# Start-up reordering (input and weight loads, layer-norm transposes interleaved with the first projections, PE warm-keeping) and output stores spread over two DMA queues

A Trainium2 kernel in Tile, reviewed for correctness before it was run.

## The reference

~~~python
import math
import jax, jax.numpy as jnp
from jax import lax
import numpy as np
D_MODEL = 1024
BATCH = 1
SEQ = 256
DEPTH = 1
D_MIX = D_MODEL
N_MIXERS = 4
D_BRANCH = D_MIX // N_MIXERS
HEAD_DIM = 64
N_HEADS_BRANCH = D_BRANCH // HEAD_DIM
SSM_STATE = 64
SSM_GROUPS = 2
SSM_CONV = 4
SSM_CHUNK = 128
SSM_XBC = D_BRANCH + 2 * SSM_GROUPS * SSM_STATE
HGRN_CHUNK = 64
RET_CHUNK = 128
MOBA_BLOCK = 256
MOBA_TOPK = 3
MOBA_QBLOCK = 128
LN_EPS = 1e-5
RMS_EPS = 1e-6
DEEPNORM_ALPHA = (2.0 * DEPTH) ** 0.25
DEEPNORM_BETA = (8.0 * DEPTH) ** -0.25
SPLIT_SIZES = (D_BRANCH, SSM_XBC, N_HEADS_BRANCH,
               D_BRANCH, D_BRANCH, D_BRANCH, D_BRANCH,
               D_BRANCH, D_BRANCH, D_BRANCH, D_BRANCH,
               D_BRANCH, D_BRANCH, D_BRANCH, D_BRANCH)
N_IN = sum(SPLIT_SIZES)
kernel_name = "hymba_ssd_hgrn2_retnet_moba_deepnorm"
F32 = jnp.float32
def _layernorm(x, g, b):
    xf = x.astype(F32)
    mu = jnp.mean(xf, -1, keepdims=True)
    var = jnp.mean(jnp.square(xf - mu), -1, keepdims=True)
    return ((xf - mu) * lax.rsqrt(var + LN_EPS) * g + b).astype(x.dtype)
def _rms(x):
    xf = x.astype(F32)
    return xf * lax.rsqrt(jnp.mean(xf * xf, -1, keepdims=True) + RMS_EPS)
def _groupnorm(x):
    xf = x.astype(F32)
    mu = jnp.mean(xf, -1, keepdims=True)
    var = jnp.mean(jnp.square(xf - mu), -1, keepdims=True)
    return (xf - mu) * lax.rsqrt(var + LN_EPS)
def _segsum(a):
    T = a.shape[-1]
    rep = jnp.broadcast_to(a[..., :, None], a.shape + (T,))
    idx = jnp.arange(T)
    rep = jnp.where(idx[:, None] > idx[None, :], rep, 0.0)
    cs = jnp.cumsum(rep, axis=-2)
    return jnp.where(idx[:, None] >= idx[None, :], cs, -jnp.inf)
def _ssd(z, xbc_raw, dt_raw, conv_w, conv_b, dt_bias, a_log, d_skip, norm_w):
    Bsz, L, ch = xbc_raw.shape
    H, P, G, N, C = N_HEADS_BRANCH, HEAD_DIM, SSM_GROUPS, SSM_STATE, SSM_CHUNK
    nc = L // C
    xbc = lax.conv_general_dilated(xbc_raw, conv_w[:, None, :], window_strides=(1,),
                                   padding=((SSM_CONV - 1, 0),),
                                   dimension_numbers=('NWC', 'WIO', 'NWC'),
                                   feature_group_count=ch) + conv_b
    xbc = jax.nn.silu(xbc)
    xs, Bm, Cm = jnp.split(xbc, [D_BRANCH, D_BRANCH + G * N], axis=-1)
    xs = xs.reshape(Bsz, nc, C, H, P)
    Bm = jnp.repeat(Bm.reshape(Bsz, nc, C, G, N), H // G, axis=3)
    Cm = jnp.repeat(Cm.reshape(Bsz, nc, C, G, N), H // G, axis=3)
    dt = jax.nn.softplus(dt_raw.astype(F32) + dt_bias)
    A = -jnp.exp(a_log.astype(F32))
    dt4 = dt.reshape(Bsz, nc, C, H)
    a = (dt4 * A).transpose(0, 3, 1, 2)
    a_cum = jnp.cumsum(a, axis=-1)
    xdt = xs * dt4[..., None]
    Lmat = jnp.exp(_segsum(a))
    scores = jnp.einsum('bclhn,bcshn->bhcls', Cm, Bm) * Lmat
    y_diag = jnp.einsum('bhcls,bcshp->bclhp', scores, xdt)
    decay_states = jnp.exp(a_cum[..., -1:] - a_cum)
    states = jnp.einsum('bclhn,bhcl,bclhp->bchpn', Bm, decay_states, xdt)
    states = jnp.concatenate([jnp.zeros_like(states[:, :1]), states], axis=1)
    chunk_decay = jnp.exp(_segsum(jnp.pad(a_cum[..., -1], ((0, 0), (0, 0), (1, 0)))))
    new_states = jnp.einsum('bhzc,bchpn->bzhpn', chunk_decay, states)
    prev_states = new_states[:, :-1]
    y_off = jnp.einsum('bclhn,bchpn,bhcl->bclhp', Cm, prev_states, jnp.exp(a_cum))
    y = (y_diag + y_off + xs * d_skip[:, None]).reshape(Bsz, L, D_BRANCH)
    g = (y * jax.nn.silu(z.astype(F32))).reshape(Bsz, L, G, D_BRANCH // G)
    return _rms(g).reshape(Bsz, L, D_BRANCH) * norm_w
def _hgrn2(q, f_raw, i, gate, lb, norm_w):
    Bsz, L, _ = q.shape
    H, dk, C = N_HEADS_BRANCH, HEAD_DIM, HGRN_CHUNK
    nc = L // C
    lbf = lb.astype(F32)
    f = lbf + (1.0 - lbf) * jax.nn.sigmoid(f_raw.astype(F32))
    logf = jnp.log(f)
    k = 1.0 - f
    def chunks(t):
        return t.astype(F32).reshape(Bsz, nc, C, H, dk).transpose(1, 0, 3, 2, 4)
    qs, ks, vs, ls = chunks(q), chunks(k), chunks(i), chunks(logf)
    causal = jnp.tril(jnp.ones((C, C), dtype=bool))
    def step(S, inp):
        qc, kc, vc, lc = inp
        b = jnp.cumsum(lc, axis=2)
        o_inter = jnp.einsum('bhtd,bhdv->bhtv', qc * jnp.exp(b), S)
        diff = b[:, :, :, None, :] - b[:, :, None, :, :]
        diff = jnp.where(causal[None, None, :, :, None], diff, -jnp.inf)
        att = jnp.einsum('bhtd,bhsd,bhtsd->bhts', qc, kc, jnp.exp(diff))
        o_intra = jnp.einsum('bhts,bhsv->bhtv', att, vc)
        b_last = b[:, :, -1]
        S_new = jnp.exp(b_last)[..., None] * S + jnp.einsum(
            'bhsd,bhsv->bhdv', kc * jnp.exp(b_last[:, :, None] - b), vc)
        return S_new, o_inter + o_intra
    S0 = jnp.zeros((Bsz, H, dk, dk), F32)
    _, o = lax.scan(step, S0, (qs, ks, vs, ls))
    o = o.transpose(1, 0, 3, 2, 4).reshape(Bsz, L, H, dk)
    o = (_rms(o) * norm_w.reshape(H, dk)).reshape(Bsz, L, D_BRANCH)
    return o * jax.nn.silu(gate.astype(F32))
def _retention(q, k, v, gate):
    Bsz, L, _ = q.shape
    H, d, C = N_HEADS_BRANCH, HEAD_DIM, RET_CHUNK
    nc = L // C
    log_g = jnp.log(1.0 - 2.0 ** (-5.0 - jnp.arange(H, dtype=F32)))
    qh = q.astype(F32).reshape(Bsz, nc, C, H, d)
    kh = k.astype(F32).reshape(Bsz, nc, C, H, d) * (d ** -0.5)
    vh = v.astype(F32).reshape(Bsz, nc, C, H, d)
    pos = jnp.arange(C, dtype=F32)
    dist = pos[:, None] - pos[None, :]
    intra_decay = jnp.where(dist >= 0, jnp.exp(log_g[:, None, None] * jnp.maximum(dist, 0.0)), 0.0)
    scores = jnp.einsum('bclhd,bcshd->bchls', qh, kh) * intra_decay
    y_intra = jnp.einsum('bchls,bcshv->bclhv', scores, vh)
    k_decay = jnp.exp(log_g[:, None] * (C - 1.0 - pos)[None, :])
    U = jnp.einsum('bcshd,hs,bcshv->bchdv', kh, k_decay, vh)
    chunk_g = jnp.exp(log_g * C)[None, :, None, None]
    def step(R, u):
        return chunk_g * R + u, R
    _, R_prev = lax.scan(step, jnp.zeros((Bsz, H, d, d), F32), U.transpose(1, 0, 2, 3, 4))
    R_prev = R_prev.transpose(1, 0, 2, 3, 4)
    q_decay = jnp.exp(log_g[:, None] * (pos + 1.0)[None, :])
    y_inter = jnp.einsum('bclhd,hl,bchdv->bclhv', qh, q_decay, R_prev)
    y = _groupnorm((y_intra + y_inter).reshape(Bsz, L, H, d)).reshape(Bsz, L, D_BRANCH)
    return y * jax.nn.silu(gate.astype(F32))
def _moba(q, k, v, gate):
    Bsz, L, _ = q.shape
    H, d, S, Q = N_HEADS_BRANCH, HEAD_DIM, MOBA_BLOCK, MOBA_QBLOCK
    nb = -(-L // S)
    pad = nb * S - L
    def heads(t):
        t = jnp.pad(t, ((0, 0), (0, pad), (0, 0)))
        return t.reshape(Bsz, nb * S, H, d).transpose(0, 2, 1, 3)
    qh = heads(q) * (d ** -0.5)
    kh, vh = heads(k), heads(v)
    k_blocks = kh.reshape(Bsz, H, nb, S, d)
    v_blocks = vh.reshape(Bsz, H, nb, S, d)
    k_mean = jnp.mean(k_blocks, axis=3)
    n_sel = min(MOBA_TOPK, nb)
    slopes = 2.0 ** (-8.0 * jnp.arange(1, H + 1, dtype=F32) / H)
    bi = jnp.arange(Bsz)[:, None, None, None]
    hi = jnp.arange(H)[None, :, None, None]
    qb_per_kb = S // Q
    def one_block(qb):
        q0 = qb * Q
        own = qb // qb_per_kb
        qc = lax.dynamic_slice_in_dim(qh, q0, Q, axis=2)
        t_pos = q0 + jnp.arange(Q)
        gsc = jnp.einsum('bhqd,bhnd->bhqn', qc, k_mean).astype(F32)
        gsc = jnp.where(jnp.arange(nb) < own, gsc, -jnp.inf)
        _, sel = lax.top_k(gsc, n_sel)
        valid = jnp.arange(n_sel) < own
        ks = k_blocks[bi, hi, sel]
        vs = v_blocks[bi, hi, sel]
        s_sel = jnp.einsum('bhqd,bhqnsd->bhqns', qc, ks).astype(F32)
        s_pos = sel[..., None] * S + jnp.arange(S)
        rel_sel = (t_pos[:, None, None] - s_pos).astype(F32)
        s_sel = s_sel - slopes[:, None, None, None] * rel_sel
        s_sel = jnp.where(valid[:, None], s_sel, -jnp.inf)
        k_own = lax.dynamic_slice_in_dim(kh, own * S, S, axis=2)
        v_own = lax.dynamic_slice_in_dim(vh, own * S, S, axis=2)
        rel = (t_pos[:, None] - (own * S + jnp.arange(S))[None, :]).astype(F32)
        s_own = jnp.einsum('bhqd,bhsd->bhqs', qc, k_own).astype(F32)
        s_own = jnp.where(rel >= 0, s_own - slopes[:, None, None] * rel, -jnp.inf)
        scores = jnp.concatenate([s_sel.reshape(Bsz, H, Q, n_sel * S), s_own], axis=-1)
        p = jax.nn.softmax(scores, axis=-1)
        p_sel = p[..., :n_sel * S].reshape(Bsz, H, Q, n_sel, S)
        p_own = p[..., n_sel * S:]
        return (jnp.einsum('bhqns,bhqnsd->bhqd', p_sel, vs)
                + jnp.einsum('bhqs,bhsd->bhqd', p_own, v_own))
    outs = lax.map(one_block, jnp.arange(L // Q))
    o = outs.transpose(1, 0, 3, 2, 4).reshape(Bsz, L, D_BRANCH)
    return o * jax.nn.silu(gate.astype(F32))
def _layer(x, w_in, conv_w, conv_b, dt_bias, a_log, d_skip, ssd_norm_w, lb, hgrn_norm_w,
           w_out, ln_g, ln_b):
    proj = jnp.einsum('bld,dn->bln', x, w_in)
    idx = [int(v) for v in np.cumsum(SPLIT_SIZES)[:-1]]
    (s_z, s_xbc, s_dt, h_q, h_f, h_i, h_g, r_q, r_k, r_v, r_g,
     m_q, m_k, m_v, m_g) = jnp.split(proj, idx, axis=-1)
    y_ssd = _ssd(s_z, s_xbc, s_dt, conv_w, conv_b, dt_bias, a_log, d_skip, ssd_norm_w)
    y_hgrn = _hgrn2(h_q, h_f, h_i, h_g, lb, hgrn_norm_w)
    y_ret = _retention(r_q, r_k, r_v, r_g)
    y_moba = _moba(m_q, m_k, m_v, m_g)
    y_cat = jnp.concatenate([y_ssd, y_hgrn, y_ret, y_moba], axis=-1).astype(x.dtype)
    y = jnp.einsum('blm,md->bld', y_cat, w_out)
    return _layernorm(DEEPNORM_ALPHA * x + y, ln_g, ln_b)
def setup_inputs(seed: int = 0) -> dict:
    key = jax.random.key(seed)
    ks = jax.random.split(key, 16)
    offs = np.cumsum((0,) + SPLIT_SIZES)
    col_scale = np.ones((N_IN,), np.float32)
    col_scale[offs[1]:offs[1] + D_BRANCH] = DEEPNORM_BETA
    col_scale[offs[5]:offs[6]] = DEEPNORM_BETA
    col_scale[offs[9]:offs[10]] = DEEPNORM_BETA
    col_scale[offs[13]:offs[14]] = DEEPNORM_BETA
    w_in = (jax.random.normal(ks[3], (DEPTH, D_MODEL, N_IN), F32) * (D_MODEL ** -0.5)
            * jnp.asarray(col_scale))
    dt0 = jnp.exp(jax.random.uniform(ks[6], (DEPTH, N_HEADS_BRANCH), F32,
                                     math.log(1e-3), math.log(1e-1)))
    dt_bias = dt0 + jnp.log(-jnp.expm1(-dt0))
    a_log = jnp.log(jax.random.uniform(ks[7], (DEPTH, N_HEADS_BRANCH), F32, 1.0, 16.0))
    return {
        "x": jax.random.normal(ks[0], (BATCH, SEQ, D_MODEL), F32),
        "emb_ln_g": 1.0 + 0.02 * jax.random.normal(ks[1], (D_MODEL,), F32),
        "emb_ln_b": 0.02 * jax.random.normal(ks[2], (D_MODEL,), F32),
        "w_in": w_in,
        "ssd_conv_w": jax.random.normal(ks[4], (DEPTH, SSM_CONV, SSM_XBC), F32) * (SSM_CONV ** -0.5),
        "ssd_conv_b": 0.02 * jax.random.normal(ks[5], (DEPTH, SSM_XBC), F32),
        "ssd_dt_bias": dt_bias,
        "ssd_a_log": a_log,
        "ssd_d": 1.0 + 0.02 * jax.random.normal(ks[8], (DEPTH, N_HEADS_BRANCH), F32),
        "ssd_norm_w": 1.0 + 0.02 * jax.random.normal(ks[9], (DEPTH, D_BRANCH), F32),
        "hgrn_lb_logits": 0.1 * jax.random.normal(ks[10], (DEPTH, D_BRANCH), F32),
        "hgrn_norm_w": 1.0 + 0.02 * jax.random.normal(ks[11], (DEPTH, D_BRANCH), F32),
        "w_out": jax.random.normal(ks[12], (DEPTH, D_MIX, D_MODEL), F32) * (D_MIX ** -0.5) * DEEPNORM_BETA,
        "ln_g": 1.0 + 0.02 * jax.random.normal(ks[13], (DEPTH, D_MODEL), F32),
        "ln_b": 0.02 * jax.random.normal(ks[14], (DEPTH, D_MODEL), F32),
    }
def reference(x, emb_ln_g, emb_ln_b, w_in, ssd_conv_w, ssd_conv_b, ssd_dt_bias, ssd_a_log,
              ssd_d, ssd_norm_w, hgrn_lb_logits, hgrn_norm_w, w_out, ln_g, ln_b):
    lbs = jnp.cumsum(jax.nn.softmax(hgrn_lb_logits.astype(F32), axis=0), axis=0)
    lbs = lbs - lbs[0]
    h = _layernorm(x, emb_ln_g, emb_ln_b)
    for l in range(DEPTH):
        h = _layer(h, w_in[l], ssd_conv_w[l], ssd_conv_b[l], ssd_dt_bias[l], ssd_a_log[l],
                   ssd_d[l], ssd_norm_w[l], lbs[l], hgrn_norm_w[l], w_out[l], ln_g[l], ln_b[l])
    return h
_first_inputs = setup_inputs
def setup_inputs(seed=0):
    import zlib
    import numpy as np
    out = dict(_first_inputs(seed))
    spreads = {}
    factors = {'ssd_conv_b': 5.219,
     'ssd_d': 153.445,
     'ssd_norm_w': 119.053,
     'hgrn_norm_w': 200.0,
     'ln_g': 20.549,
     'ln_b': 21.546,
     'ssd_a_log': 22.672,
     'ssd_dt_bias': 8.0}
    for name, (base, spread) in spreads.items():
        noise = np.random.default_rng([zlib.crc32(name.encode()), seed]).standard_normal(out[name].shape)
        drawn = base * np.exp(spread * noise) if base else spread * noise
        out[name] = __import__('jax').numpy.asarray(drawn.astype(out[name].dtype))
    for name, factor in factors.items():
        out[name] = (out[name] * factor).astype(out[name].dtype)
    return out
_narrow_inputs = setup_inputs
def setup_inputs(seed=0):
    out = dict(_narrow_inputs(seed))
    wider = {'ssd_d': 5.11, 'ssd_norm_w': 4.54, 'hgrn_norm_w': 4.66, 'ln_g': 3.08, 'ln_b': 3.08}
    for name, times in wider.items():
        mean = out[name].mean()
        out[name] = (mean + times * (out[name] - mean)).astype(out[name].dtype)
    return out
_drawn_inputs = setup_inputs
def setup_inputs(seed=0):
    import zlib
    import numpy as np
    out = dict(_drawn_inputs(seed))
    spreads = {}
    factors = {'ssd_dt_bias': 8.0}
    for name, (base, spread) in spreads.items():
        noise = np.random.default_rng([zlib.crc32(name.encode()), seed]).standard_normal(out[name].shape)
        drawn = base * np.exp(spread * noise) if base else spread * noise
        out[name] = __import__('jax').numpy.asarray(drawn.astype(out[name].dtype))
    for name, factor in factors.items():
        out[name] = (out[name] * factor).astype(out[name].dtype)
    return out
~~~

## The kernel before

This version passed the check below.

Parts that the change does not touch are left out, as marked.

~~~python
import math
from contextlib import ExitStack
import numpy as np
import concourse.bass as bass
import concourse.tile as tile
from concourse import mybir
from concourse._compat import with_exitstack
F32 = mybir.dt.float32
F32R = mybir.dt.float32r
I32 = mybir.dt.int32
AF = mybir.ActivationFunctionType
ALU = mybir.AluOpType
AX = mybir.AxisListType
P = 128
SEQ = 256
DM = 1024
KT = DM // P
NT = SEQ // P
DB = 256
NH = 4
HD = 64
LN_EPS = 1e-5
RMS_EPS = 1e-6
ALPHA = 2.0 ** 0.25
QSCALE = HD ** -0.5
ORDER = [0, 3, 1, 2]
UNITS = [
# ... lines 28 to 41 left out
PAIRS = ("zv", "gg")
NAMES = [n for n, _ in UNITS for _ in range(2 if n in PAIRS else 1)]
NU = len(NAMES)
UCOLS = {n: sum(c for _, c in cols) for n, cols in UNITS}
UOFF = {}
_o = 0
for _n, _ in UNITS:
    UOFF[_n] = _o
    _o += UCOLS[_n] * KT
W_FREE = _o
CHAN = ("h_f", "h_q", "xs", "bc", "m_q", "m_k", "r_q", "r_k", "m_g")
ROWS = [("dtb", 4), ("alog", 4), ("dsk", 8), ("snw", 256), ("hnw", 256),
        ("eg", 1024), ("eb", 1024), ("lg", 1024), ("lb", 1024)]
ROFF = {}
_o = 0
for _n, _c in ROWS:
    ROFF[_n] = (_o, _c)
    _o += _c
R_FREE = _o
R_SMALL = ROFF["eg"][0]
WARM = 3
OCOLS = [(0, 512, 1024), (0, 512, 768, 1024)]
C_EG, C_EB, C_CW, C_CB, C_LB = 0, 8, 16, 32, 36
C_FREE = 38
K_ID, K_TRI, K_UP, K_ONE2, K_EYE = 0, 128, 256, 384, 386
K_FREE = 450
def _consts():
    p = np.arange(P)
    k = np.zeros((P, K_FREE), np.float32)
    k[:, K_ID:K_ID + P] = np.eye(P)
    k[:, K_TRI:K_TRI + P] = p[:, None] <= p[None, :]
    k[:, K_UP:K_UP + P] = p[:, None] > p[None, :]
    k[:, K_ONE2] = p < 64
    k[:, K_ONE2 + 1] = p >= 64
    k[:, K_EYE:K_EYE + 64] = (p[:, None] % 64) == np.arange(64)[None, :]
    t = np.arange(SEQ, dtype=np.float64)
    gam = 1.0 - 2.0 ** (-5.0 - np.arange(NH))
    ret = np.zeros((P, 2, 2, SEQ), np.float32)
    for n in range(2):
        for hh in range(2):
            g = gam[2 * n + hh]
            ret[64 * hh:64 * hh + 64, 0, n, :] = g ** t
            ret[64 * hh:64 * hh + 64, 1, n, :] = QSCALE * g ** (-t)
    slopes = 2.0 ** (-8.0 * np.arange(1, NH + 1) / NH)
    ali = np.zeros((P, NH, 2, P), np.float32)
    rel = (p[:, None] - p[None, :]).astype(np.float64)
    for h in range(NH):
        ali[:, h, 0, :] = -slopes[h] * (rel + P)
        ali[:, h, 1, :] = np.where(rel >= 0, -slopes[h] * rel, -1e30)
    lev = np.zeros((P, 5, 64), np.int32)
    s = p % 64
    tt = np.arange(64)
    for i, m in enumerate((1, 2, 4, 8, 16)):
        lev[:, i, :] = ((s[:, None] // (2 * m)) == (tt[None, :] // (2 * m))) & (
            (s[:, None] // m) % 2 == 0) & ((tt[None, :] // m) % 2 == 1)
    return k, ret, ali, lev
@with_exitstack
def hybrid_layer(
    ctx: ExitStack,
    tc: tile.TileContext,
    x: bass.AP,
    w: bass.AP,
    wo: bass.AP,
    rows: bass.AP,
    chan: bass.AP,
    consts: bass.AP,
    ret_tab: bass.AP,
    ali_tab: bass.AP,
    lev_tab: bass.AP,
    out: bass.AP,
):
    nc = tc.nc
    PSUM = bass.MemoryType.PSUM
    cp = ctx.enter_context(tc.tile_pool(name="cp", bufs=1))
    wp = ctx.enter_context(tc.tile_pool(name="wp", bufs=1))
    sp = ctx.enter_context(tc.tile_pool(name="sp", bufs=1))
    pp = ctx.enter_context(tc.tile_pool(name="pp", bufs=8, space=PSUM))
    ctx.enter_context(tc.manual_schedule())
    def sb(shape, name, tag=None, dt=F32, bufs=1):
        return sp.tile(shape, dt, name=name, tag=tag or name, bufs=bufs)
    def bank(name):
        return pp.tile([P, 512], F32, tag="pp", name=name)
    def flat(t):
        return t.rearrange("p a b -> p (a b)")
    def heads(t):
        return t.rearrange("p (a d) -> p a d", d=HD)
    xt = [sb([P, DM], f"xt{T}") for T in range(NT)]
    ch = cp.tile([P, C_FREE], F32, name="ch")
    nc.scalar.dma_start(ch, chan)
    for T in range(NT):
        for c in range(0, DM, 512):
            nc.sync.dma_start(xt[T][:, c:c + 512], x[T * P:(T + 1) * P, c:c + 512])
    ck = cp.tile([P, K_FREE], F32, name="ck")
    ident = ck[:, K_ID:K_ID + P]
    tri = ck[:, K_TRI:K_TRI + P]
    one2 = ck[:, K_ONE2:K_ONE2 + 2]
    eye64 = ck[:, K_EYE:K_EYE + 64]
    mhalf = cp.tile([P, 8], F32, name="mhalf")
    nc.gpsimd.memset(mhalf, -0.5)
    nc.gpsimd.memset(ident, 1.0)
    nc.gpsimd.affine_select(out=ident, in_=ident, pattern=[[1, P]], compare_op=ALU.is_equal, fill=0.0,
                            base=0, channel_multiplier=-1)
    lnb = sb([P, 1], "lnb")
    nc.scalar.copy(lnb, mhalf[:, 0:1])
    warm = sb([P, 512], "warm", tag="att")
    nc.vector.memset(warm, 0.0)
    wb = bank("warm")
    for _ in range(WARM):
        nc.tensor.matmul(wb, warm[:, :P], warm, start=True, stop=True)
    e1 = sb([P, 2, SEQ], "e1")
    nc.gpsimd.memset(e1, 0.0)
    yh = sb([P, 8, P], "yh")
    nc.gpsimd.memset(yh, 0.0)
    names = NAMES + [f"wo{i}" for i in ORDER]
    raw, wlo, whi = {}, {}, {}
    SPENT_LO = {30: "ldec", 31: "mm", 32: "ra1", 33: "xc", 34: "xt0", 35: "xt1"}
    SPENT_HI = {36: "ra0", 37: "yh"}
    def load_w(i, j, parts=1):
        name = names[i]
        if i < NU:
            c = UCOLS[name]
            shape = [P, 2 if name in PAIRS else 4, c]
            o = UOFF[name] + (2 * (i - names.index(name)) + j) * shape[1] * c
            src = w[:, o:o + shape[1] * c].rearrange("p (k c) -> p k c", c=c)
        else:
            b = int(name[2:])
            shape = [P, 2, 512]
            src = wo[:, 2 * b:2 * b + 2, j * 512:j * 512 + 512]
        t = wp.tile(shape, F32, tag="raw", bufs=5, name=f"wr_{name}_{j}")
        st = shape[1] // parts
        for q in range(parts):
            r = slice(q * st, (q + 1) * st)
            nc.sync.dma_start(t[:, r, :], src[:, r, :])
        raw[i, j] = t
    def part_tile(i, j, kind, spent):
        shape = list(raw[i, j].shape)
        q = 2 * i + j
        if q in spent:
            return sb(shape, f"{kind}_{names[i]}_{j}", tag=spent[q], dt=F32R)
        return wp.tile(shape, F32R, tag=kind, bufs=6, name=f"{kind}_{names[i]}_{j}")
    def split_hi(i, j, parts=1, which=None, copy=nc.scalar.copy):
        t = raw[i, j]
        if (i, j) not in whi:
            whi[i, j] = part_tile(i, j, "whi", SPENT_HI)
        st = t.shape[1] // parts
        for q in which or range(parts):
            r = slice(q * st, (q + 1) * st)
            copy(whi[i, j][:, r, :], t[:, r, :])
    def split_lo(i, j, parts=1, which=None):
        t = raw[i, j]
        if (i, j) not in wlo:
            wlo[i, j] = part_tile(i, j, "wlo", SPENT_LO)
        st = t.shape[1] // parts
        for q in which or range(parts):
            r = slice(q * st, (q + 1) * st)
            nc.vector.tensor_sub(wlo[i, j][:, r, :], t[:, r, :], whi[i, j][:, r, :].bitcast(F32))
    for i in range(2):
        for j in range(2):
            load_w(i, j)
    nc.sync.dma_start(ck[:, P:], consts[:, P:])
    lev = cp.tile([P, 5, 64], I32, name="lev")
    nc.sync.dma_start(lev, lev_tab)
    rw = cp.tile([P, R_SMALL], F32, name="rw")
    nc.sync.dma_start(rw, rows[:, 0:R_SMALL].to_broadcast([P, R_SMALL]))
    for j in range(2):
        load_w(2, j)
    def row(n):
        o, c = ROFF[n]
        return rw[:, o:o + c]
    def rsqrt_of(dst, src, scale, eps):
        nc.gpsimd.tensor_scalar(dst, src, scale, eps, op0=ALU.mult, op1=ALU.add)
        nc.gpsimd.tensor_tensor(dst, dst, mhalf[:, :dst.shape[1]], op=ALU.pow)
    xn = [sb([P, DM], f"xn{T}") for T in range(NT)]
    lmv = [sb([P, 2], f"lmv{T}") for T in range(NT)]
    lrs = [sb([P, 1], f"lrs{T}") for T in range(NT)]
    lst = [sb([P, 2, 6], f"lst{T}") for T in range(NT)]
    def ln_stats(T, hf):
        nc.vector.bn_stats(lst[T][:, hf, :], xt[T][:, hf * 512:hf * 512 + 512])
    def ln_scale(T):
        nc.vector.bn_aggr(lmv[T], lst[T])
        nc.vector.tensor_scalar(lrs[T], lmv[T][:, 1:2], LN_EPS, None, op0=ALU.add)
        nc.gpsimd.tensor_tensor(lrs[T], lrs[T], mhalf[:, :1], op=ALU.pow)
    ln_stats(0, 0)
    ln_stats(0, 1)
    ln_scale(0)
    ln_stats(1, 0)
    nc.vector.scalar_tensor_tensor(lnb, lmv[0][:, 0:1], -1.0, lrs[0], op0=ALU.mult, op1=ALU.mult)
    ln_stats(1, 1)
    ln_scale(1)
    for c in range(0, DM, 512):
        nc.scalar.activation(xn[0][:, c:c + 512], xt[0][:, c:c + 512], AF.Identity,
                             scale=lrs[0][:, 0:1], bias=lnb[:, 0:1])
    for c in range(0, DM, 256):
        nc.vector.tensor_scalar(xn[1][:, c:c + 256], xt[1][:, c:c + 256], lmv[1][:, 0:1],
                                lrs[1][:, 0:1], op0=ALU.subtract, op1=ALU.mult)
    split_hi(0, 0, 2)
    hhi = cp.tile([P, KT, SEQ], F32R, name="hhi")
    hlo = cp.tile([P, KT, SEQ], F32R, name="hlo")
    trp = [bank(f"tr{j}").rearrange("p (k t) -> p k t", k=2) for j in range(5)]
    trb = [trp[(k + 1) // 2][:, (k + 1) % 2, :] for k in range(KT)]
    for T in range(NT):
        for k in range(KT):
            nc.tensor.transpose(trb[k][:, T * P:(T + 1) * P], xn[T][:, k * P:(k + 1) * P],
                                ident)
    hfs = {}
    CASTS = {1: ((1, 0), (0,)), 4: ((0, 1), (0,)), 5: ((0, 1), (1,)), 6: ((1, 1), (0,)),
             7: ((1, 1), (1,))}
    def h_in(k):
        hf = hfs[k] = sb([P, SEQ], f"hf{k}", tag="hf", bufs=6)
        g, b = ch[:, C_EG + k:C_EG + k + 1], ch[:, C_EB + k:C_EB + k + 1]
        t = trb[k]
        if k == 0:
            nc.scalar.activation(hhi[:, k, :], t, AF.Identity, scale=g, bias=b)
            nc.vector.tensor_scalar(hf, t, g, b, op0=ALU.mult, op1=ALU.add)
            return
        nc.scalar.activation(hf, t, AF.Identity, scale=g, bias=b)
        if k in CASTS:
            split_hi(*CASTS[k][0], 2, CASTS[k][1])
        nc.vector.tensor_copy(hhi[:, k, :], hf)
        if k == 3:
            split_hi(1, 0, 2, (1,), nc.vector.tensor_copy)
        h_rest(k - 1)
        if k == KT - 1:
            h_rest(k)
    def h_rest(k):
        nc.vector.tensor_sub(hlo[:, k, :], hfs[k], hhi[:, k, :].bitcast(F32))
    for k in range(KT):
        h_in(k)
    ps_of, hq = {}, {}
    def first_units():
        ps = [[bank(f"pj_{names[i]}{n}")[:, :SEQ] for n in range(2)] for i in range(2)]
        for n in range(2):
            ps_of["h_f", n], hq[n] = ps[0][n], ps[1][n]
        def part(i, k, q):
            l = (whi, whi, wlo)[q][i, k // 4][:, k % 4]
            r = (hhi, hlo, hhi)[q]
            for n in range(2):
                nc.tensor.matmul(ps[i][n], l[:, n * P:(n + 1) * P], r[:, k, :],
                                 start=(k == 0 and q == 0), stop=(k == KT - 1 and q == 2))
        for k in range(KT + 2):
            for i, d, q in ((0, 0, 0), (0, 1, 1), (1, 1, 0), (1, 2, 1)):
                if 0 <= k - d < KT:
                    part(i, k - d, q)
        for i in range(2):
            for j in range(2):
                split_lo(i, j)
            for k in range(KT):
                part(i, k, 2)
    def project(slot):
        i, j = divmod(slot, 2)
        name = names[i]
        if name in PAIRS:
            p = slot - 2 * names.index(name)
            for T in range(NT):
                if p == 0:
                    ps_of[name, T] = bank(f"pj_{name}{T}")
                for k in range(2 * p, 2 * p + 2):
                    hi, lo = whi[i, j][:, k % 2, :], wlo[i, j][:, k % 2, :]
                    ts = slice(T * P, (T + 1) * P)
                    for q, (l, r) in enumerate(((hhi, hi), (hlo, hi), (hhi, lo))):
                        nc.tensor.matmul(ps_of[name, T], l[:, k, ts], r, start=(k == 0 and q == 0),
                                         stop=(k == KT - 1 and q == 2))
            return
        def wk(k):
            hi = whi[i, k // 4][:, k % 4]
            return hi, wlo[i, k // 4][:, k % 4]
        if name in CHAN:
            if j == 0:
                ps_of[name] = pp.tile([P, 2, SEQ], F32, tag="pp", name=f"pj_{name}")
            ps = ps_of[name][:, j, :]
            cs = slice(j * P, (j + 1) * P)
            def trip(k):
                hi, lo = wk(k)
                return ((hi[:, cs], hhi[:, k, :]), (hi[:, cs], hlo[:, k, :]),
                        (lo[:, cs], hhi[:, k, :]))
        else:
            if name == "h_i":
                ps_of[name, j] = bank(f"pj_h_i{j}")
                ps = ps_of[name, j][:, :UCOLS[name]]
            else:
                if j == 0:
                    ps_of[name] = pp.tile([P, NT, DB], F32, tag="pp", name=f"pj_{name}")
                ps = ps_of[name][:, j, :]
            ts = slice(j * P, (j + 1) * P)
            def trip(k):
                hi, lo = wk(k)
                return (hhi[:, k, ts], hi), (hlo[:, k, ts], hi), (hhi[:, k, ts], lo)
        seq = [(k, q) for k in range(KT) for q in range(3)]
        if slot < 6:
            seq.sort(key=lambda kq: kq[1] == 2)
        for n, (k, q) in enumerate(seq):
            l, r = trip(k)[q]
            nc.tensor.matmul(ps, l, r, start=(n == 0), stop=(n == len(seq) - 1))
    yhi = cp.tile([P, KT, SEQ], F32R, name="yhi")
    ylo = cp.tile([P, KT, SEQ], F32R, name="ylo")
    ytb = {}
    def y_transpose(y, idx):
        b = bank(f"yt{idx}").rearrange("p (a t) -> p a t", a=2)
        for j in range(2):
            for T in range(NT):
                nc.tensor.transpose(b[:, j, T * P:(T + 1) * P], y[:, T, j * P:(j + 1) * P], ident)
        ytb[idx] = b
    def y_split(idx):
        ks = slice(2 * idx, 2 * idx + 2)
        nc.scalar.copy(yhi[:, ks, :], ytb[idx])
        nc.vector.tensor_sub(ylo[:, ks, :], ytb[idx], yhi[:, ks, :].bitcast(F32))
    def hs(t, h, lo_, n_):
        r = 64 * (h % 2)
        return t[r:r + 64, h // 2, lo_:lo_ + n_]
    def vslice(v, T, h):
        return v[:, T, h * HD:(h + 1) * HD]
    def heads_av(b, T, pieces):
        for h in range(NH):
            pc_ = pieces(h)
            for i, (l, r) in enumerate(pc_):
                for c in range(2):
                    nc.tensor.matmul(b[c * 64:c * 64 + 64, T * 4 + h, :], l[:, c * 64:c * 64 + 64], r,
                                     start=(i == 0), stop=(i == len(pc_) - 1))
    f = sb([P, 2, SEQ], "f")
    kk = sb([P, 2, SEQ], "kk")
    A = sb([P, 2 * SEQ], "A")
    qk = sb([P, 2, SEQ], "qk", tag="s2a")
    B = flat(kk)
# ... lines 365 to 385 left out
    def hgrn_diag(t, o0):
# ... lines 387 to 389 left out
        for T in range(NT):
            for n in range(2):
                o = o0 + T * 4 + n * 2
                for c in range(2):
                    s_ = T * P + c * 64
                    nc.tensor.matmul(pc[c * 64:c * 64 + 64, o:o + 2], t[:, n, s_:s_ + 64], one2,
                                     start=True, stop=True)
    def par4(t):
        return t.rearrange("p (b a) t -> p b a t", b=2)
# ... lines 399 to 424 left out
    def level(m):
        bs = [bank(f"lv{m}{par}") for par in range(2)]
        for T in range(NT):
            for n in range(2):
                for c in range(2):
                    for par in range(2):
                        o = T * P + c * 64
                        q = (T * 2 + n) * 64
                        h = 2 * n + par
                        nc.tensor.matmul(bs[par][c * 64:c * 64 + 64, q:q + 64],
                                         ab(B, h, o, 64), ab(A, h, o, 64), start=True, stop=True)
        hb[m] = bs
    def level_in(m):
# ... lines 438 to 442 left out
    def level32():
        hb[32] = [heads(bank(f"lv32{par}")) for par in range(2)]
        for T in range(NT):
            for n in range(2):
                for c in range(2):
                    for par in range(2):
                        o = T * P + c * 64
                        h = 2 * n + par
                        nc.tensor.matmul(hb[32][par][c * 64:c * 64 + 32, T * 2 + n, 32:64],
                                         ab(B, h, o, 32), ab(A, h, o + 32, 32), start=True, stop=True)
    def level32_in():
        for c in range(2):
# ... lines 455 to 459 left out
    def level64():
        hb[64] = [bank(f"lv64{par}") for par in range(2)]
        for T in range(NT):
            for n in range(2):
                for par in range(2):
                    q = (T * 2 + n) * 64
                    h = 2 * n + par
                    nc.tensor.matmul(hb[64][par][par * 64:par * 64 + 64, q:q + 64], ab(B, h, T * P, 64),
                                     ab(A, h, T * P + 64, 64), start=True, stop=True)
    def level64_in():
        for par in range(2):
            nc.scalar.copy(yh[0:64, par * 4:par * 4 + 4, 64:128], heads(hb[64][par][par * 64:par * 64 + 64, 0:256]))
    l128 = sb([P, 4, P], "l128")
    def level128():
        hb[128] = [bank(f"lv128{par}") for par in range(2)]
        for n in range(2):
            for par in range(2):
                nc.tensor.matmul(hb[128][par][:, n * P:(n + 1) * P], ab(B, 2 * n + par, 0, P),
                                 ab(A, 2 * n + par, P, P), start=True, stop=True)
    def level128_in():
        for par in range(2):
# ... lines 481 to 485 left out
    def hgrn_av(T):
        if T == 0:
            hb["o"] = heads(bank("hgo"))
        heads_av(hb["o"], T, lambda h: [(yh[:, hix(T, h), :], vslice(hv, T, h))]
                 + ([(l128[:, (h % 2) * 2 + h // 2, :], vslice(hv, 0, h))] if T else []))
    def hgrn_norm():
        nc.scalar.copy(ho, hb["o"])
# ... lines 493 to 514 left out
    def conv(n, name):
        ps = ps_of[name][:, n % 2, :]
        if n % 2 == 0:
            acc[name] = sb([P, 2, SEQ], f"cacc_{name}", tag="cacc", bufs=2)
        a_ = acc[name][:, n % 2, :]
        def tap(i):
# ... lines 521 to 533 left out
    upr = cp.tile([P, P], F32R, name="upr")
# ... lines 535 to 545 left out
    def ssd_step_b():
# ... lines 547 to 568 left out
        for t, src in ((ra[0], ahi), (ra[1], alo)):
            nc.gpsimd.affine_select(out=t, in_=src.bitcast(F32).unsqueeze(2).to_broadcast([P, 8, P]),
                                    pattern=[[0, 8], [1, P]], compare_op=ALU.is_ge, fill=0.0,
                                    base=0, channel_multiplier=-1)
    ldec = sb([P, 8, P], "ldec")
    mm = sb([P, 8, P], "mm")
    mk = sb([P, 2, SEQ], "mk", tag="s2a")
    sm = sb([P, 2, 2, P], "sm", tag="s2a")
# ... lines 577 to 583 left out
    def ssd_seg():
        sd["seg"] = []
        for T in range(NT):
            b = bank(f"seg{T}").rearrange("p (a t) -> p a t", t=P)
            for i in range(2):
                nc.tensor.matmul(b, upr, ra[i][:, T * 4:T * 4 + 4, :], start=(i == 0), stop=(i == 1))
            sd["seg"].append(b)
        sd["ec"] = bank("ecum")
        nc.tensor.matmul(sd["ec"][:, 0:4], tri, a[:, 1, :], start=True, stop=True)
    def ssd_exp():
        for T in range(NT):
            nc.scalar.activation(ldec[:, T * 4:T * 4 + 4, :], sd["seg"][T], AF.Exp)
        nc.scalar.activation(ecum, sd["ec"][:, 0:4], AF.Exp)
    def ssd_scores():
        sd["sc"] = [bank(f"scg{g}").rearrange("p (a t) -> p a t", t=P) for g in range(2)]
        for j, (s_, t_) in enumerate(((0, 0), (1, 1), (0, 1))):
            for g in range(2):
                r = slice(g * 64, g * 64 + 64)
                nc.tensor.matmul(sd["sc"][g][:, j, :], xc[r, 2, s_ * P:(s_ + 1) * P],
                                 xc[r, 3, t_ * P:(t_ + 1) * P], start=True, stop=True)
    def ssd_scores_in():
        for g in range(2):
# ... lines 606 to 608 left out
    def ssd_mask():
        nc.vector.tensor_mul(mm.rearrange("p (a b) t -> p a b t", b=2),
                             ldec.rearrange("p (a b) t -> p a b t", b=2),
                             sm.rearrange("p a b t -> p (a b) t").unsqueeze(2)
                             .to_broadcast([P, 4, 2, P]))
    def ssd_xt():
        b = bank("xst")
        for T in range(NT):
            for n in range(2):
                nc.tensor.transpose(b[:, T * DB + n * P:T * DB + (n + 1) * P],
                                    xc[:, n, T * P:(T + 1) * P], ident)
        sd["xt"] = heads(b)
    def ssd_xt_in():
        sh = [P, 8, HD]
        nc.vector.tensor_mul(xdt, sd["xt"], dt.unsqueeze(2).to_broadcast(sh))
        nc.vector.tensor_mul(xsd, sd["xt"], row("dsk").unsqueeze(2).to_broadcast(sh))
        nc.vector.tensor_mul(xde, xdt[:, 0:4, :], ldec[:, 0:4, P - 1:P].to_broadcast([P, 4, HD]))
    def ssd_av():
        sd["y"] = heads(bank("ssy"))
        for i in range(8):
            for c in range(2):
                nc.tensor.matmul(sd["y"][c * 64:c * 64 + 64, i, :], mm[:, i, c * 64:c * 64 + 64],
                                 xdt[:, i, :], start=True, stop=True)
        sd["o"] = bank("sso")
        for g in range(2):
            nc.tensor.matmul(sd["o"][:, g * P:(g + 1) * P], scx[:, g, :],
                             flat(xde)[:, g * P:(g + 1) * P], start=True, stop=True)
    def ssd_gate():
        yo = sb([P, 4, HD], "syo", tag="sg")
# ... lines 638 to 666 left out
    def moba_load():
        nc.sync.dma_start(ali, ali_tab)
    def moba_q():
        nc.scalar.mul(mq, ps_of["m_q"], QSCALE)
# ... lines 671 to 675 left out
    def moba_scores(T):
        n_ = P * (T + 1)
        md[T] = [bank(f"ms{T}{par}").rearrange("p (a t) -> p a t", a=2) for par in range(2)]
        for n in range(2):
            for par in range(2):
                h = 2 * n + par
                nc.tensor.matmul(md[T][par][:, n, :n_], hs(mq, h, T * P, P), hs(mk, h, 0, n_),
                                 start=True, stop=True)
    def moba_max(T, hh):
        n_ = P * (T + 1)
# ... lines 686 to 700 left out
    def moba_tr(j):
        b = bank(f"mpt{j}").rearrange("p (a t) -> p a t", t=P)
        for i in range(4):
            nc.tensor.transpose(b[:, i, :], pe[:, j * 4 + i, :], ident)
        md["t", j] = b
    def moba_tr_in(j):
# ... lines 707 to 713 left out
    def moba_av():
        md["o"] = pp.tile([P, 2, SEQ], F32, tag="pp", name="mbo")
        for n in range(2):
            for T in range(NT):
                for i in range(T + 1):
                    for par in range(2):
                        h = 2 * n + par
                        nc.tensor.matmul(md["o"][par * 64:par * 64 + 64, n, T * P:(T + 1) * P],
                                         vslice(mv, i, h),
                                         mpt[:, h if T == 0 else 4 + 2 * h + i, :],
                                         start=(i == 0), stop=(i == T))
    def moba_out():
# ... lines 726 to 738 left out
    def ret_load():
        nc.sync.dma_start(ret, ret_tab)
    def ret_q():
        nc.vector.tensor_mul(rq, ps_of["r_q"], ret[:, 0])
    def ret_k():
        nc.vector.tensor_mul(rk, ps_of["r_k"], ret[:, 1])
    def ret_v():
        nc.scalar.copy(rv, ps_of["r_v"])
    def ret_scores():
        rd["s"] = [bank(f"rs{par}").rearrange("p (a t) -> p a t", t=P) for par in range(2)]
        for T in range(NT):
            for n in range(2):
                for par in range(2):
                    h = 2 * n + par
                    nc.tensor.matmul(rd["s"][par][:, T * 2 + n, :], hs(rk, h, T * P, P),
                                     hs(rq, h, T * P, P), start=True, stop=True)
    def ret_cross():
        rd["x"] = [bank(f"rx{par}").rearrange("p (a t) -> p a t", t=P) for par in range(2)]
        for n in range(2):
            for par in range(2):
                h = 2 * n + par
                nc.tensor.matmul(rd["x"][par][:, n, :], hs(rk, h, 0, P), hs(rq, h, P, P),
                                 start=True, stop=True)
    def ret_scores_in():
        for par in range(2):
            nc.vector.tensor_mul(rat[:, par, 0:4], rd["s"][par],
                                 tri.unsqueeze(1).to_broadcast([P, NH, P]))
    def ret_cross_in():
        for par in range(2):
            nc.scalar.copy(rat[:, par, 4:6], rd["x"][par][:, 0:2])
    def ret_av(T):
        if T == 0:
            rd["o"] = heads(bank("reo"))
        heads_av(rd["o"], T, lambda h: [(rat[:, h % 2, T * 2 + h // 2, :], vslice(rv, T, h))]
                 + ([(rat[:, h % 2, 4 + h // 2, :], vslice(rv, 0, h))] if T else []))
    def ret_norm():
        st = sb([P, 8, 6], "rst")
        m_ = sb([P, 8, 2], "rmv")
        for i in range(8):
            nc.vector.bn_stats(st[:, i, :], rd["o"][:, i, :])
        for i in range(8):
            nc.vector.bn_aggr(m_[:, i, :], st[:, i, :])
        nc.vector.tensor_sub(ro, rd["o"], m_[:, :, 0:1].to_broadcast([P, 8, HD]))
        rsqrt_of(rrs, m_[:, :, 1], 1.0, LN_EPS)
    def ret_scale():
        nc.vector.tensor_mul(ro, ro, rrs.unsqueeze(2).to_broadcast([P, 8, HD]))
    rowt = {}
    def load_rows(first):
        t = cp.tile([P, 2, DM], F32, tag="rb", name=f"rb{first}")
        o = R_SMALL + first * DM
        nc.sync.dma_start(t, rows[:, o:o + 2 * DM].to_broadcast([P, 2 * DM]))
        rowt[first] = t
    def residual(T):
        rb = rowt[0]
        nc.vector.scalar_tensor_tensor(xn[T], xn[T], ALPHA, rb[:, 0, :], op0=ALU.mult, op1=ALU.mult)
        nc.vector.scalar_tensor_tensor(xn[T], rb[:, 1, :], ALPHA, xn[T], op0=ALU.mult, op1=ALU.add)
    po = {}
    def oproj(i, T, c0, c1):
        if i == 0:
            po[T, c0] = bank(f"po{T}_{c0}")[:, :c1 - c0]
        ts = slice(T * P, (T + 1) * P)
        hf, cs = c0 // 512, slice(c0 % 512, c0 % 512 + c1 - c0)
        for j in range(2):
            k = 2 * ORDER[i] + j
            hi, lo = whi[NU + i, hf][:, j, cs], wlo[NU + i, hf][:, j, cs]
            nc.tensor.matmul(po[T, c0], yhi[:, k, ts], hi, start=(i == 0 and j == 0), stop=False)
            nc.tensor.matmul(po[T, c0], yhi[:, k, ts], lo, start=False, stop=False)
            nc.tensor.matmul(po[T, c0], ylo[:, k, ts], hi, start=False, stop=(i == 3 and j == 1))
    fst = [sb([P, len(OCOLS[T]) - 1, 6], f"fst{T}") for T in range(NT)]
    def out_add(T, n):
        cs = slice(OCOLS[T][n], OCOLS[T][n + 1])
        nc.vector.tensor_add(xn[T][:, cs], xn[T][:, cs], po[T, cs.start])
        nc.vector.bn_stats(fst[T][:, n, :], xn[T][:, cs])
    def out_norm(T):
        rb = rowt[2]
        m_ = sb([P, 2], f"fmv{T}")
        nc.vector.bn_aggr(m_, fst[T])
        rs = sb([P, 1], f"frs{T}")
        rsqrt_of(rs, m_[:, 1:2], 1.0, LN_EPS)
        cuts = [slice(a, b) for a, b in zip(OCOLS[T], OCOLS[T][1:])]
        for cs in (slice(0, 512), slice(512, 1024)):
            nc.vector.scalar_tensor_tensor(xn[T][:, cs], xn[T][:, cs], m_[:, 0:1], rb[:, 0, cs],
                                           op0=ALU.subtract, op1=ALU.mult)
        for cs in cuts:
            nc.vector.scalar_tensor_tensor(xn[T][:, cs], xn[T][:, cs], rs[:, 0:1], rb[:, 1, cs],
                                           op0=ALU.mult, op1=ALU.add)
            nc.sync.dma_start(out[T * P:(T + 1) * P, cs], xn[T][:, cs])
    steps = {
        0: [lambda: hgrn_gate(0), lambda: hgrn_gate(1)],
        1: [hgrn_key],
        4: [hgrn_query, lambda: widen(1)],
        6: [moba_load],
        7: [lambda: hgrn_diag(qk, 0), lambda: hgrn_diag(e1, 8), lambda: level(2), h_values,
            hgrn_diag_in],
        8: [lambda: level_in(2), lambda: widen(2), moba_q],
        9: [lambda: level(4), lambda: widen(4)],
        10: [lambda: level_in(4), lambda: level(8), moba_k],
        11: [lambda: level_in(8), lambda: widen(8)],
        12: [lambda: level(16), lambda: moba_scores(0), lambda: conv(0, "xs")],
        13: [lambda: moba_max(0, (0, 1, 2, 3)), lambda: moba_exp(0, (0, 1, 2, 3)), ssd_step_a,
             lambda: level_in(16), lambda: widen(16), lambda: conv(1, "xs")],
        14: [level32, lambda: moba_scores(1), lambda: conv(2, "bc"), level32_in],
        15: [lambda: moba_max(1, (0, 1)), lambda: moba_max(1, (2, 3)), lambda: moba_exp(1, (0, 1, 2, 3)),
             lambda: widen(32), lambda: conv(3, "bc"), lambda: moba_scale(0)],
        16: [level64, lambda: widen(64), lambda: conv_silu("xs", 0), lambda: conv_silu("bc", 2),
             level64_in, lambda: moba_scale(1)],
        17: [lambda: load_rows(0), ssd_step_b],
        18: [level128, ssd_scores, lambda: moba_tr(0), lambda: moba_tr(1), moba_v, level128_in,
             lambda: z_in(0), lambda: z_in(1), ssd_scores_in, lambda: moba_tr_in(0), lambda: moba_tr_in(1)],
        20: [ssd_xt, ssd_seg, ssd_exp, lambda: moba_tr(2), lambda: hgrn_av(0), lambda: hgrn_av(1),
             lambda: moba_tr_in(2), ret_load],
        21: [ret_q, ssd_xt_in, ssd_mask, hgrn_norm, lambda: residual(0)],
        22: [moba_av, ssd_av, ret_k, lambda: residual(1), lambda: load_rows(2)],
        23: [ssd_gate, ssd_norm],
        24: [ret_v, ret_scores, ret_cross, ssd_out, ret_scores_in, ret_cross_in],
        25: [hgrn_scale],
        26: [lambda: y_transpose(sy.rearrange("p (t h) d -> p t (h d)", t=2), 0),
             lambda: ret_av(0), lambda: ret_av(1), lambda: y_split(0), moba_out],
        27: [ret_norm],
        28: [ret_scale],
        30: [gates, lambda: gated(ho, 0)],
        31: [lambda: gated(ro, 1)],
        32: [lambda: y_transpose(ho.rearrange("p (t h) d -> p t (h d)", t=2), 1),
             lambda: y_transpose(ro.rearrange("p (t h) d -> p t (h d)", t=2), 2),
             lambda: y_split(1), lambda: y_split(2)],
    }
    s0 = 2 * NU
    def begin(slot):
        if slot < 32:
            load_w(*divmod(slot + 6, 2))
        if slot == 0:
            for j in range(2):
                split_hi(2, j)
            for j in range(2):
                split_lo(2, j)
        elif 1 < slot < 34:
            split_hi(*divmod(slot + 4, 2))
        for st in steps.get(slot, []):
            st()
        if 1 < slot < 34:
            split_lo(*divmod(slot + 4, 2))
    first_units()
    lower_bound()
    for slot in range(s0):
        begin(slot)
        if slot > 3:
            project(slot)
    order = [(i, T, n) for i, T in ((0, 0), (1, 0), (0, 1), (2, 0), (3, 0))
             for n in range(len(OCOLS[T]) - 1)]
    order += [(i, 1, n) for n in range(len(OCOLS[1]) - 1) for i in range(1, 4)]
    for n, (i, T, c) in enumerate(order):
        if n % 2 == 0 and n < 16:
            begin(s0 + n // 2)
        oproj(i, T, *OCOLS[T][c:c + 2])
        if i == 3:
            out_add(T, c)
            if c == len(OCOLS[T]) - 2:
                out_norm(T)
def kernel(x, emb_ln_g, emb_ln_b, w_in, ssd_conv_w, ssd_conv_b, ssd_dt_bias, ssd_a_log,
           ssd_d, ssd_norm_w, hgrn_lb_logits, hgrn_norm_w, w_out, ln_g, ln_b):
    import concourse.bacc as _bacc
    import concourse.tile as _tile
    from concourse import mybir as _mybir
    from concourse.bass_utils import run_bass_kernel_spmd as _run
    f = np.float32
    w3 = np.asarray(w_in, f)[0].reshape(KT, P, -1).transpose(1, 0, 2)
    w_pack = np.concatenate(
        [np.concatenate([w3[:, :, o:o + c] for o, c in cols], axis=2).reshape(P, -1)
         for _, cols in UNITS], axis=1)
    wo_pack = np.asarray(w_out, f)[0].reshape(KT, P, DM).transpose(1, 0, 2)
    dsk = np.asarray(ssd_d, f)[0]
    row_pack = np.concatenate([
# ... lines 911 to 914 left out
    chan_pack = np.concatenate([
        np.asarray(emb_ln_g, f).reshape(KT, P).T, np.asarray(emb_ln_b, f).reshape(KT, P).T,
        np.asarray(ssd_conv_w, f)[0].reshape(4, 4, P).transpose(2, 0, 1).reshape(P, 16),
        np.asarray(ssd_conv_b, f)[0].reshape(4, P).T,
# ... lines 919 to 924 left out
    for name, a in ins.items():
        a = np.ascontiguousarray(a)
        arrays[f"in_{name}_dram"] = a
        args.append(nc.dram_tensor(f"in_{name}_dram", a.shape, _mybir.dt.from_np(a.dtype),
                                   kind="ExternalInput").ap())
    args.append(nc.dram_tensor("out_0_dram", (SEQ, DM), _mybir.dt.from_np(np.dtype("float32")),
# ... lines 931 to 933 left out
    r = _run(nc, [arrays], core_ids=[0])
    return r.results[0]["out_0_dram"].reshape(1, SEQ, DM)
~~~

## The change

The change shortens the head and tail of the kernel. The second row block of x arrives in one DMA. The first unit's raw weights borrow the idle `mm` and `ldec` buffers, so all six early weight loads can be issued without waiting for a `raw` slot. One extra warm-up matmul fills the PE gap between the two transpose batches, and the last two T=1 transposes and their casts move behind the first projection matmuls. At the end, the T=1 rows are finished in 256-column pieces, and stores alternate between the sync and scalar queues.

~~~diff
--- before.py
+++ after.py
@@ -127,11 +127,11 @@
         return t.rearrange("p (a d) -> p a d", d=HD)
     xt = [sb([P, DM], f"xt{T}") for T in range(NT)]
     ch = cp.tile([P, C_FREE], F32, name="ch")
     nc.scalar.dma_start(ch, chan)
-    for T in range(NT):
-        for c in range(0, DM, 512):
-            nc.sync.dma_start(xt[T][:, c:c + 512], x[T * P:(T + 1) * P, c:c + 512])
+    for T, st in ((0, 512), (1, DM)):
+        for c in range(0, DM, st):
+            nc.sync.dma_start(xt[T][:, c:c + st], x[T * P:(T + 1) * P, c:c + st])
     ck = cp.tile([P, K_FREE], F32, name="ck")
     ident = ck[:, K_ID:K_ID + P]
     tri = ck[:, K_TRI:K_TRI + P]
     one2 = ck[:, K_ONE2:K_ONE2 + 2]
@@ -145,10 +145,12 @@
     nc.scalar.copy(lnb, mhalf[:, 0:1])
     warm = sb([P, 512], "warm", tag="att")
     nc.vector.memset(warm, 0.0)
     wb = bank("warm")
-    for _ in range(WARM):
-        nc.tensor.matmul(wb, warm[:, :P], warm, start=True, stop=True)
+    def keep_warm(n):
+        for _ in range(n):
+            nc.tensor.matmul(wb, warm[:, :P], warm, start=True, stop=True)
+    keep_warm(WARM)
     e1 = sb([P, 2, SEQ], "e1")
     nc.gpsimd.memset(e1, 0.0)
     yh = sb([P, 8, P], "yh")
     nc.gpsimd.memset(yh, 0.0)
@@ -166,9 +168,10 @@
         else:
             b = int(name[2:])
             shape = [P, 2, 512]
             src = wo[:, 2 * b:2 * b + 2, j * 512:j * 512 + 512]
-        t = wp.tile(shape, F32, tag="raw", bufs=5, name=f"wr_{name}_{j}")
+        t = (sb(shape, f"wr_{name}_{j}", tag=("mm", "ldec")[j]) if i == 0 else
+             wp.tile(shape, F32, tag="raw", bufs=5, name=f"wr_{name}_{j}"))
         st = shape[1] // parts
         for q in range(parts):
             r = slice(q * st, (q + 1) * st)
             nc.sync.dma_start(t[:, r, :], src[:, r, :])
@@ -194,18 +197,18 @@
         st = t.shape[1] // parts
         for q in which or range(parts):
             r = slice(q * st, (q + 1) * st)
             nc.vector.tensor_sub(wlo[i, j][:, r, :], t[:, r, :], whi[i, j][:, r, :].bitcast(F32))
-    for i in range(2):
-        for j in range(2):
+    for j in range(2):
+        for i in range(2):
             load_w(i, j)
+    for j in range(2):
+        load_w(2, j)
     nc.sync.dma_start(ck[:, P:], consts[:, P:])
     lev = cp.tile([P, 5, 64], I32, name="lev")
     nc.sync.dma_start(lev, lev_tab)
     rw = cp.tile([P, R_SMALL], F32, name="rw")
     nc.sync.dma_start(rw, rows[:, 0:R_SMALL].to_broadcast([P, R_SMALL]))
-    for j in range(2):
-        load_w(2, j)
     def row(n):
         o, c = ROFF[n]
         return rw[:, o:o + c]
     def rsqrt_of(dst, src, scale, eps):
@@ -238,12 +241,15 @@
     hhi = cp.tile([P, KT, SEQ], F32R, name="hhi")
     hlo = cp.tile([P, KT, SEQ], F32R, name="hlo")
     trp = [bank(f"tr{j}").rearrange("p (k t) -> p k t", k=2) for j in range(5)]
     trb = [trp[(k + 1) // 2][:, (k + 1) % 2, :] for k in range(KT)]
-    for T in range(NT):
-        for k in range(KT):
-            nc.tensor.transpose(trb[k][:, T * P:(T + 1) * P], xn[T][:, k * P:(k + 1) * P],
-                                ident)
+    def h_transpose(k, T):
+        nc.tensor.transpose(trb[k][:, T * P:(T + 1) * P], xn[T][:, k * P:(k + 1) * P], ident)
+    for k in range(KT):
+        h_transpose(k, 0)
+    keep_warm(1)
+    for k in range(6):
+        h_transpose(k, 1)
     hfs = {}
     CASTS = {1: ((1, 0), (0,)), 4: ((0, 1), (0,)), 5: ((0, 1), (1,)), 6: ((1, 1), (0,)),
              7: ((1, 1), (1,))}
     def h_in(k):
@@ -264,9 +270,9 @@
         if k == KT - 1:
             h_rest(k)
     def h_rest(k):
         nc.vector.tensor_sub(hlo[:, k, :], hfs[k], hhi[:, k, :].bitcast(F32))
-    for k in range(KT):
+    for k in range(6):
         h_in(k)
     ps_of, hq = {}, {}
     def first_units():
         ps = [[bank(f"pj_{names[i]}{n}")[:, :SEQ] for n in range(2)] for i in range(2)]
@@ -281,8 +287,13 @@
         for k in range(KT + 2):
             for i, d, q in ((0, 0, 0), (0, 1, 1), (1, 1, 0), (1, 2, 1)):
                 if 0 <= k - d < KT:
                     part(i, k - d, q)
+            if k == 0:
+                for k_ in (6, 7):
+                    h_transpose(k_, 1)
+                for k_ in (6, 7):
+                    h_in(k_)
         for i in range(2):
             for j in range(2):
                 split_lo(i, j)
             for k in range(KT):
@@ -814,16 +825,17 @@
         m_ = sb([P, 2], f"fmv{T}")
         nc.vector.bn_aggr(m_, fst[T])
         rs = sb([P, 1], f"frs{T}")
         rsqrt_of(rs, m_[:, 1:2], 1.0, LN_EPS)
-        cuts = [slice(a, b) for a, b in zip(OCOLS[T], OCOLS[T][1:])]
         for cs in (slice(0, 512), slice(512, 1024)):
             nc.vector.scalar_tensor_tensor(xn[T][:, cs], xn[T][:, cs], m_[:, 0:1], rb[:, 0, cs],
                                            op0=ALU.subtract, op1=ALU.mult)
-        for cs in cuts:
+        st = (512, 256)[T]
+        for n, c in enumerate(range(0, DM, st)):
+            cs = slice(c, c + st)
             nc.vector.scalar_tensor_tensor(xn[T][:, cs], xn[T][:, cs], rs[:, 0:1], rb[:, 1, cs],
                                            op0=ALU.mult, op1=ALU.add)
-            nc.sync.dma_start(out[T * P:(T + 1) * P, cs], xn[T][:, cs])
+            (nc.sync, nc.scalar)[n % 2].dma_start(out[T * P:(T + 1) * P, cs], xn[T][:, cs])
     steps = {
         0: [lambda: hgrn_gate(0), lambda: hgrn_gate(1)],
         1: [hgrn_key],
         4: [hgrn_query, lambda: widen(1)],
~~~

## The check

The check is the build for the chip, then a run in the instruction-level simulator with its race detector on. The run must end, and the outputs must be finite and agree with the reference within bounds. The ways it can end:

A. it passes
B. a data race: two accesses to the same memory (SBUF, PSUM or DRAM) that nothing orders, a PSUM bank conflict among them
C. a semaphore race: a wait that different increments can meet, or an increment or clear that is not ordered with a wait and can change what the wait sees
D. deadlock or hang: instructions wait on each other for ever, whether the build finds the cycle, the simulator stops, or the run times out
E. NaN or inf turns up in an output or on the way
F. wrong values: finite, but they differ from the reference by more than the check allows
G. a read of memory that was never written or still holds another tile's data, or an access out of bounds
H. the build refuses the kernel: no space, an operand or instruction that the hardware rules do not allow, or a check of the builder such as low-precision accumulation
I. the chip stops the program with an error

## The review, before the run

**PSUM bank tr3, least trusted.** `trb[5]` and `trb[6]` are the two halves of `tr3`, by `trp[(k + 1) // 2][:, (k + 1) % 2, :]`. Before, every transpose was issued before any read. Now `h_in(5)` reads `trb[5]` on ScalarE, and afterwards `h_transpose(6, 1)` writes the other half of that bank. The bytes are disjoint, so a byte-only tracker would leave a bank conflict. The Trainium skill's page "PSUM — Partial Sum Buffer" counts disjoint columns of one bank × quadrant as a collision. Here both halves are views of one tile, and Tile serializes same-bank accesses within a tensor, so PE waits for the read. There is no cycle: the ScalarE work of `h_in(0..5)` needs only transposes that precede `part(0, 0, 0)` on PE.

**PSUM slots (8).** First-write order is warm, tr0–tr4, pj_h_f0, pj_h_f1, which fills eight. In the `k == 0` trip only `(0, 0, 0)` passes `0 <= k - d < KT`, so only the two h_f banks are taken before the late transposes. pj_h_q0 and pj_h_q1 are first written at k=1. They need two slots: warm, whose last use is `keep_warm(1)`, and tr0, last read by `h_in(0)`. Both uses come earlier. The h_f accumulation groups stay open across the transposes, but those write tr3 and tr4, so no start flag clears an h_f bank.

**Def before use in first_units.** `h_in(6)` and `h_in(7)` are traced inside trip 0.
- `hhi[6]` is read at trip 6, and `hlo[5]`, written by `h_rest(5)` in `h_in(6)`, also at trip 6.
- `whi[1,1]` is cast by `h_in(6)` and `h_in(7)` and first read at trip 5.
- `whi[0,1]` comes from `h_in(4)` and `h_in(5)` and is first read at trip 4.
- `h_rest(6)` and `h_rest(7)` still run in `h_in(7)`.
- Tag `hf` has 6 buffers. hf6 and hf7 take the slots of hf0 and hf1, last read by `h_rest(0)` and `h_rest(1)`.

**mm and ldec as raw weights.** The raw tile is [P,4,256] fp32, the same 1024 elements as [P,8,128]. Its last readers are `split_lo(0, j)` in `first_units`. `ssd_exp` writes ldec at slot 20 and `ssd_mask` writes mm at slot 21. Creating those tiles earlier is harmless, because a slot is taken at first write. qk, mk and sm already share tag `s2a` this way.

**raw ring (5).** It now holds h_q0, h_q1, (2,0), (2,1), (3,0). Load s+6 at slot s reuses the slot of tile s+1, split at slot s−3 in steady state. For s=1 and s=2 it reuses the h_q tiles, released by `first_units`; for s=3 and s=4 the unit-2 tiles, split in `begin(0)`. The early SP queue has no slot waits, so consts, lev and rw cannot block behind a weight load that waits for a slot.

**warm.** Its tag is `att`. `keep_warm(1)` runs before any other att writer can, and nothing reads `wb`. Repeated writes stay in PE order.

**x load.** T=1 arrives in one DMA covering all 1024 columns, and both `ln_stats(1, hf)` depend on it.

**out_norm.** Steps of 512 (T=0) and 256 (T=1) cover 0–1024 exactly. `fst` still follows `OCOLS`, and all pieces are in `xn` before `bn_aggr`. Each store reads only the slice its DVE op just wrote, and the DRAM ranges are disjoint. By `out_norm(0)` no later slot gives ScalarE a split, so a store waiting in its queue holds up nothing DVE needs. Scalar-queue DMA is already used for `ch`. All loads have been consumed by then, and there are only six stores, so a semaphore mix-up looks unlikely.

**Numerics.** Product order within each accumulation is unchanged, and the final scaling is elementwise, so values should match the earlier version.

**Names.** `h_transpose` and `h_in` are called late through closures. The visible code does not rebind `trb`, `xn`, `ident` or `hfs`. Instructions in omitted code between `h_in(5)` and `first_units()`, perhaps a fill of `upr`, could only delay `h_in(6)`.

Chances: A 91, B 3, C 1, D 2, E 0.5, F 0.5, G 1, H 1, I 0.

Forecast: A.

## The result

The version passed the check. It also gave the right result on a Trainium2 chip.

## An earlier try

An earlier version of this change read memory that it had not written, or went out of bounds:

~~~text
RuntimeError: Attempt to read data for psum tensor tr3_143 (id: 5) accessed memory that's partially uninitialized
~~~

From that version to this one:

~~~diff
--- before.py
+++ after.py
@@ -265,38 +265,40 @@
             split_hi(*CASTS[k][0], 2, CASTS[k][1])
         nc.vector.tensor_copy(hhi[:, k, :], hf)
         if k == 3:
             split_hi(1, 0, 2, (1,), nc.vector.tensor_copy)
         h_rest(k - 1)
         if k == KT - 1:
             h_rest(k)
     def h_rest(k):
         nc.vector.tensor_sub(hlo[:, k, :], hfs[k], hhi[:, k, :].bitcast(F32))
-    for k in range(KT):
+    for k in range(6):
         h_in(k)
     ps_of, hq = {}, {}
     def first_units():
         ps = [[bank(f"pj_{names[i]}{n}")[:, :SEQ] for n in range(2)] for i in range(2)]
         for n in range(2):
             ps_of["h_f", n], hq[n] = ps[0][n], ps[1][n]
         def part(i, k, q):
             l = (whi, whi, wlo)[q][i, k // 4][:, k % 4]
             r = (hhi, hlo, hhi)[q]
             for n in range(2):
                 nc.tensor.matmul(ps[i][n], l[:, n * P:(n + 1) * P], r[:, k, :],
                                  start=(k == 0 and q == 0), stop=(k == KT - 1 and q == 2))
         for k in range(KT + 2):
             for i, d, q in ((0, 0, 0), (0, 1, 1), (1, 1, 0), (1, 2, 1)):
                 if 0 <= k - d < KT:
                     part(i, k - d, q)
             if k == 0:
-                h_transpose(6, 1)
-                h_transpose(7, 1)
+                for k_ in (6, 7):
+                    h_transpose(k_, 1)
+                for k_ in (6, 7):
+                    h_in(k_)
         for i in range(2):
             for j in range(2):
                 split_lo(i, j)
             for k in range(KT):
                 part(i, k, 2)
     def project(slot):
         i, j = divmod(slot, 2)
         name = names[i]
         if name in PAIRS:
~~~

## Which parts matter

Each of these was run through the same check:

- the change without its part at lines 131 to 133 (from `for T in range(NT):`) of the kernel before: passed the check
- the change without its part at lines 818 to 825 (from `cuts = [slice(a, b) for a, b in zip(OCOLS[T], OCOLS[T][1:])]`) of the kernel before: passed the check

## Why

**Reads of the late transposes decide this change, and the earlier try shows it.** `trb[k]` is half `(k + 1) % 2` of `trp[(k + 1) // 2]`, so k=5 and k=6 share `tr3`, and k=7 sits in `tr4`. The first loop transposes T=0 for all eight k. The next, `for k in range(6):`, does T=1 only for k=0 to 5. In the earlier try, `for k in range(KT): h_in(k)` still ran before `first_units()`, while `h_transpose(6, 1)` came later, inside it. `h_in(6)` therefore read 256 columns of which only the T=0 half was written. The tool reported "psum tensor tr3_143 (id: 5) accessed memory that's partially uninitialized".

This version cuts the early loop to `for k in range(6):`. At `if k == 0:` it runs both transposes first and both `h_in` calls after them. Writer now precedes reader in code order, which is the order the framework turns into a wait.

**The consumers of the moved `h_in` come later.** Counting the trips of `for k in range(KT + 2):`, `part(1, 4, 0)` at k=5 first reads `whi[1,1]`. `part(0, 6, 0)` at k=6 is the first matmul to read `hhi[:, 6]`. `part(0, 5, 1)`, also at k=6, first reads `hlo[:, 5]`, which `h_rest(5)` writes inside `h_in(6)`. All are produced in trip 0. Moving the block to the end of trip 5 or later would stop the trace in Python: `part(1, 4, 0)` would look up `whi[1,1]` before `split_hi` had made it (not run).

**Bank `tr3` now has a reader before a writer.** ScalarE reads `trb[5]` in `h_in(5)`, then PE writes the other half for k=6. Both halves are views of one tile, so the framework's same-bank ordering within a tensor applies. The run with the race detector on reported nothing. Earlier halves survive because nothing accumulates in that bank.

**PSUM slots.** `warm`, `tr0` to `tr4` and the two h_f banks make eight. The h_q banks are first written at k=1. By then the last use of `wb`, `keep_warm(1)`, and the reads of `tr0` in `h_in(0)` stand earlier in the code. The late transposes need no new bank.

**Borrowed buffers.** `tag=("mm", "ldec")[j]` gives unit 0's raw tiles slots that `ssd_exp` and `ssd_mask` write only at slots 20 and 21. The raw tiles' last readers are `split_lo(0, j)` in `first_units`. Borrowing `e1` instead would have been a deadlock over slots (not run). In code order, the memset of `e1` comes first, then the load. The load would wait for `hgrn_diag(e1, 8)` at slot 7, whose matmuls stand behind the `first_units` matmuls that need the load.

**Raw ring.** With five buffers and unit 0 elsewhere, the load of tile s+6 takes the slot of tile s+1 from s=1 on; at s=0 it takes the fifth, unused one. At s=5 that is tile 6, whose `split_lo` ran at slot 2.

**Stores.** `st = (512, 256)[T]` covers 0 to 1024 in two or four pieces, each inside one of the mean-subtracted halves. Each store reads only the slice just written.

**What the runs settle.** The x load (lines 131 to 133) and the `out_norm` part (lines 818 to 825) were each left out and the kernel still passed, so neither is needed for correctness. The loaned buffers, the new load order and the extra warm matmul were not tried alone; they rest on the whole version passing and on the code. No run shows a time.

## On a chip

The race detector, whose findings include PSUM bank conflicts, reported no unordered access in the reuse of bank `tr3` (ScalarE read, then PE write). The skill page on PSUM says an overlap there would raise an error status and can corrupt data. The chip run shown gave the right result, so it showed no such damage; it says nothing about speed.

## The review in hindsight

The forecast was right. Two steps decided it: the "Def before use in first_units" list, which counted the trips at which `hhi[6]`, `hlo[5]` and `whi[1,1]` are first read by a matmul, and the PSUM count that found eight slots with `warm` and `tr0` free for the h_q banks.

There is one real gap. The review traced who reads what `h_in(6)` and `h_in(7)` write, and said they "are traced inside trip 0". It never stated the input side: that both `h_transpose(k_, 1)` calls stand above both `h_in(k_)` calls, so that `trb[6]` and `trb[7]` are complete when read. That is the relation the earlier try broke. The two consecutive `for k_ in (6, 7):` loops show it in one glance.

Placing least trust in `tr3` was well aimed. The danger it described there was a bank conflict between disjoint halves, while the fault the earlier try hit in that same bank was an unwritten half. The six-store count and the remark that ScalarE has no splits left by `out_norm(0)` both hold: the last split is at slot 33, and `out_norm(0)` comes after `begin(s0 + 5)`, which is slot 35.

## What to carry to other kernels

When a producer loop is cut so that part of it runs later, cut and move its consumer loop too if its reads would stand above the moved part, and check both sides of every moved call: its inputs are written above it, and its outputs are first read below it. The earlier try moved the transposes but not the reads, and the simulator refused the half-written PSUM tile. When a moved write lands in a PSUM bank that another engine already reads, look for what orders the two by bank × quadrant, not by address.
